# A change to a kernel

A Trainium2 kernel in raw Bass. Each change is traced through the code before it is run; then its result is given, and at the end why.

## The inputs

From the reference program:

~~~python
D_MODEL = 1024
BATCH = 1
SEQ = 1024
DEPTH = 2
DEC_BATCH = 8
DEC_SEQ = 1
PAST_LEN = 1024
PAGE_SIZE = 128
MIX_W = D_MODEL
POOL_W = MIX_W // 2
POOL_WINDOWS = (2, 4, 8, 16)
POOL_GROUPS = len(POOL_WINDOWS)
POOL_GC = POOL_W // POOL_GROUPS
POOL_HIST = max(POOL_WINDOWS) - 1
ATTN_W = MIX_W - POOL_W
HEAD_DIM = 64
VDIM = 2 * HEAD_DIM
N_HEADS = ATTN_W // VDIM
IN_W = POOL_W + 3 * ATTN_W
D_FF = 2816
CONV_W = 3
ROPE_THETA = 10000.0
Q_BLOCK = 128
EPS = 1e-6
kernel_name = "hymba_pool_diffattn_convffn_step"
F32 = jnp.float32
_drawn_inputs = setup_inputs
def setup_inputs(seed: int = 0) -> dict:
    key = jax.random.key(seed)
    ks = jax.random.split(key, 24)
    n = lambda i, shape: jax.random.normal(ks[i], shape, F32)
    n_pages = PAST_LEN // PAGE_SIZE
    n_used = DEC_BATCH * n_pages
    n_pool = n_used + max(1, n_used // 4)
    page_table = jax.random.permutation(ks[0], n_pool)[:n_used].reshape(DEC_BATCH, n_pages).astype(jnp.int32)
    return {
        "x_prompt": n(1, (BATCH, SEQ, D_MODEL)),
        "x_sample": n(2, (DEC_BATCH, DEC_SEQ, D_MODEL)),
        "cache_k": n(3, (DEPTH, n_pool, PAGE_SIZE, N_HEADS, VDIM)),
        "cache_v": n(4, (DEPTH, n_pool, PAGE_SIZE, N_HEADS, VDIM)),
        "state_pool": n(5, (DEPTH, DEC_BATCH, POOL_HIST, POOL_W)),
        "state_conv": n(6, (DEPTH, DEC_BATCH, CONV_W - 1, D_FF)),
        "page_table": page_table,
        "norm1_g": 1.0 + 0.02 * n(7, (DEPTH, D_MODEL)),
        "w_in": n(8, (DEPTH, D_MODEL, IN_W)) * D_MODEL ** -0.5,
        "pool_w": n(9, (DEPTH, POOL_GROUPS, POOL_GC, POOL_GC)) * POOL_GC ** -0.5,
        "pool_scale": 1.0 + 0.1 * n(10, (DEPTH, POOL_W)),
        "lam_q1": 0.1 * n(11, (DEPTH, HEAD_DIM)),
        "lam_k1": 0.1 * n(12, (DEPTH, HEAD_DIM)),
        "lam_q2": 0.1 * n(13, (DEPTH, HEAD_DIM)),
        "lam_k2": 0.1 * n(14, (DEPTH, HEAD_DIM)),
        "subln_g": 1.0 + 0.02 * n(15, (DEPTH, VDIM)),
        "w_out": n(16, (DEPTH, MIX_W, D_MODEL)) * MIX_W ** -0.5,
        "norm2_g": 1.0 + 0.02 * n(17, (DEPTH, D_MODEL)),
        "w_up": n(18, (DEPTH, D_MODEL, 2 * D_FF)) * D_MODEL ** -0.5,
        "conv_w": n(19, (DEPTH, CONV_W, D_FF)) * CONV_W ** -0.5,
        "conv_b": 0.01 * n(20, (DEPTH, D_FF)),
        "w_down": n(21, (DEPTH, D_FF, D_MODEL)) * D_FF ** -0.5,
        "final_g": 1.0 + 0.02 * n(22, (D_MODEL,)),
    }
def setup_inputs(seed=0):
    import zlib
    import numpy as np
    out = dict(_drawn_inputs(seed))
    spreads = {}
    factors = {'subln_g': 4.849, 'conv_b': 21.941, 'final_g': 8.065, 'norm2_g': 2.806}
    for name, (base, spread) in spreads.items():
        noise = np.random.default_rng([zlib.crc32(name.encode()), seed]).standard_normal(out[name].shape)
        drawn = base * np.exp(spread * noise) if base else spread * noise
        out[name] = __import__('jax').numpy.asarray(drawn.astype(out[name].dtype))
    for name, factor in factors.items():
        out[name] = (out[name] * factor).astype(out[name].dtype)
    return out
~~~

## The kernel

This version passes the check below. Parts that the changes do not touch are left out, as marked.

~~~python
import math
from contextlib import ExitStack
import numpy as np
import concourse.bass as bass
from concourse import mybir
F32 = mybir.dt.float32
F32R = mybir.dt.float32r
I32 = mybir.dt.int32
BF16 = mybir.dt.bfloat16
ALU = mybir.AluOpType
ACT = mybir.ActivationFunctionType
AX_X = mybir.AxisListType.X
P = 128
D_MODEL, SEQ, DEPTH, DEC_BATCH = 1024, 1024, 2, 8
PAST_LEN, PAGE_SIZE = 1024, 128
N_PAGES = PAST_LEN // PAGE_SIZE
RUN = 8
# ... lines 18 to 20 left out
N_HEADS, HEAD_DIM = 4, 64
# ... lines 22 to 26 left out
T = SEQ + DEC_BATCH
NT = 3
TW = T // NT
KC = D_MODEL // P
FC = D_FF // P
QT_N = SEQ // P
# ... lines 33 to 37 left out
U_K, U_Q, U_V = (lambda h: 4 + 3 * h), (lambda h: 5 + 3 * h), (lambda h: 6 + 3 * h)
U_O, U_Z, U_FFN = 16, 24, 25
U_LAYER = U_FFN + 3 * FC
CHUNKS, RAW_CHUNKS, CHUNK_AT = 6, 3, 18
# ... lines 42 to 75 left out
def constants():
# ... lines 77 to 83 left out
    put("rowsel", np.tile(np.eye(8), (2, 1)), slice(0, 16))
# ... lines 85 to 97 left out
    half = HEAD_DIM // 2
# ... lines 99 to 106 left out
def hybrid_decoder_kernel(nc, x_prompt, x_sample, cache_k, cache_v, state_pool, state_conv, page_table, w_in, pool_w,
# ... lines 108 to 110 left out
    with ExitStack() as ctx:
        SBUF_AT = [16512]
        def sb(name, shape, dt=F32):
            width = 2 if dt == BF16 else 4
            at = SBUF_AT[0]
            SBUF_AT[0] += -(-math.prod(shape[1:]) * width // 32) * 32
            return nc.alloc_sbuf_tensor_at(name, shape, dt, offset=at)
        def over(name, shape, at, dt=F32):
            return nc.alloc_sbuf_tensor_at(name, shape, dt, offset=at)
        def sem(name):
            return ctx.enter_context(nc.semaphore(name))
# ... lines 122 to 127 left out
        w_lo = sb("w_lo", [P, SLOTS, 1024], F32R)
        CON_AT = SBUF_AT[0]
        con = sb("con", [P, CON_W])
        par = sb("par", [P, DEPTH, P])
        mask = sb("mask", [P, 2, P], BF16)
        stat = sb("stat", [P, 2, 8])
        small = sb("small", [P, 48])
        nrs = sb("nrs", [P, QT_N + 1])
# ... lines 136 to 142 stand in the diff
        lam = sb("lam", [P, 16])
        pages = sb("pages", [P, DEC_BATCH], I32)
        idx = sb("idx", [P, DEPTH * N_HEADS, DEC_BATCH], I32)
        ARENA_AT = SBUF_AT[0]
        arena = sb("arena", [P, 15360])
        assert SBUF_AT[0] <= 229368, SBUF_AT[0]
        def area(at, width):
            return arena[:, at:at + width]
# ... lines 151 to 167 stand in the diff
        sq_buf = (area(9280, PAIRS * 2 * TW), area(12032, PAIRS * 2 * TW))
        pool_b = area(1032, 1167)
        u_ext = (area(4263, 1167), area(5430, 1167))
        pool_a = area(6597, 1167)
        hist = area(7764, 480).rearrange("p (h b j) -> p h b j", h=N_HEADS, b=8)
        pw = area(9280 + 4 * T, 512)
        pool_d = [area(9280 + T * h, T) for h in range(N_HEADS)]
        y_st = [area(2199, T)] + pool_d[:3]
# ... lines 176 to 187 left out
        bank = ctx.enter_context(nc.psum_tensor("bank", [P, 8, 512], F32))
        table_in, rope_in, params_in, lam_in_s, pages_in = (sem("table_in"), sem("rope_in"), sem("params_in"),
                                                            sem("lam_landed"), sem("pages_in"))
        x_in = [sem(f"x_in{i}") for i in range(QT_N + 1)]
        raw_in = [sem(f"raw_landed{i}") for i in range(SLOTS)]
        page_in = [sem(f"page_landed{i}") for i in range(4)]
        pw_in, st_in, sc_in, rot_in = (sem("pool_w_landed"), sem("state_pool_landed"), sem("state_conv_landed"),
                                       sem("rotated_landed"))
        k_out_s, v_out_s, ks_out_s, vs_out_s, u_out_s = (sem("k_stored"), sem("v_stored"), sem("k_sample_stored"),
                                                         sem("v_sample_stored"), sem("u_stored"))
        conv_out_s, pool_copy, y_out = sem("conv_stored"), sem("pool_copied"), sem("y_stored")
        y_spilled, o_spilled = sem("y_spilled"), [sem("o0_spilled"), sem("o1_spilled")]
        bank_full = [sem(f"bank{b}_full") for b in range(8)]
        bank_free = [sem(f"bank{b}_free") for b in range(8)]
        fg_full, fg_free = [sem("ffn0_full"), sem("ffn1_full")], [sem("ffn0_free"), sem("ffn1_free")]
        w_hi_done, w_lo_done = sem("w_hi_done"), sem("w_lo_done")
        chunk_hi, chunk_lo = sem("chunk_hi_done"), sem("chunk_lo_done")
        chunk_in = [sem(f"chunk{c}_landed") for c in range(RAW_CHUNKS, CHUNKS)]
        sq_done, sum_done, hi_done, lo_done = sem("sq_done"), sem("square_sums"), sem("act_hi_done"), sem("act_lo_done")
        norm_rs, norm_diag = sem("norm_rs"), sem("norm_diag")
        d_done, y_sent, roped, qk_done = (sem("pool_d_done"), sem("y_done"), sem("roped"), sem("self_scores"))
        q_spilled, q_spread = sem("q_spilled"), sem("q_spread")
        k_mul, k_red = sem("k_multiplied"), sem("k_reduced")
# ... lines 211 to 217 stand in the diff
                                                        sem("gate_lo_done"))
        dve_step, act_step, lam_sum, lam_exp = sem("dve_step"), sem("act_step"), sem("lam_sum"), sem("lam_exp")
        y_done, acc_done = sem("y_scaled"), sem("acc_done")
        def c_(name, rows=slice(None)):
            a, w = CON[name]
            return con[rows, a:a + w]
# ... lines 224 to 226 left out
        def sl(n, width):
# ... lines 228 to 231 left out
        ident, ones = c_("ident"), c_("ones")
        cos, sin = c_("cos"), c_("sin")
        def cols(t):
            return slice(t * TW, (t + 1) * TW)
        def tile_of(i):
            return cols(T_ORDER[i])
        def block_of(n):
            return (SEQ, DEC_BATCH) if n == QT_N else (ORDER[n] * P, P)
# ... lines 240 to 247 stand in the diff
                return 2 * QT_N - 1 - n
            return n
        USES, USE = [0] * 8, {}
        def claim(pe, name, b):
            USE[name] = (b, USES[b])
            if USES[b]:
                pe.wait_ge(bank_free[b], USES[b])
            USES[b] += 1
            return b
# ... lines 257 to 259 left out
        def full(eng, name):
            b, n = USE[name]
            eng.wait_ge(bank_full[b], n + 1)
            return b
        def freed(eng, name):
            b, n = USE[name]
            eng.wait_ge(bank_free[b], n + 1)
# ... lines 267 to 307 left out
                assert n < U_FFN + 2
                f_full(eng, ffn_use(l, 0, n - U_FFN - 1))
# ... lines 310 to 316 stand in the diff
        spill = nc.dram_tensor("mix_spill", [CHUNKS, P, T], F32).ap()
        q_rows = nc.dram_tensor("q_rows", [DEC_BATCH, P], F32).ap()
# ... lines 319 to 322 left out
        def _(pe):
# ... lines 324 to 328 left out
            for t in range(QT_N + 1):
# ... lines 330 to 335 left out
                ins.then_inc(bank_full[b], 1)
            def sums(ni, i):
# ... lines 338 to 342 left out
                ins.then_inc(bank_full[b], 1)
            def spread(ni, i):
                b = claim(pe, ("spread", ni, i), 7)
                pe.wait_ge(norm_diag, (ni * NT + i) * 2 + 2)
                pe.matmul(bank[:, b, 0:TW], ones, rb[:, tile_of(i)], start=True, stop=True).then_inc(bank_full[b], 1)
# ... lines 348 to 427 left out
            def scores(it, s):
# ... lines 429 to 443 left out
                for c, (b, rows) in enumerate(halves):
                    pe.matmul(last[c], mask[:, 0, :], mask[:, 1, :], start=False, stop=True
                              ).then_inc(bank_full[b], 1)
            def turn_p(it, s, r):
# ... lines 448 to 452 left out
                ins.then_inc(bank_full[b], 1)
            def weigh(it, s):
# ... lines 455 to 463 left out
                ins.then_inc(bank_full[b], 1)
            def turn_out(it, n):
                b = claim(pe, ("to", it, n), 6)
                if n == QT_N:
                    freed(pe, ("so", it))
                    pe.transpose(bank[:, b, 0:8], o_norm8, ident[0:8, 0:8]).then_inc(bank_full[b], 1)
                else:
                    freed(pe, ("o", it, n))
                    pe.transpose(bank[:, b, 0:P], o_norm, ident).then_inc(bank_full[b], 1)
            def turn_v(it, r, b):
                claim(pe, ("vt", it, r), b)
                l, h = it // N_HEADS, it % N_HEADS
                if r == 0:
                    freed(pe, ("g", l, U_V(h), NT - 1))
                for a in range(4):
                    i = 4 * r + a
                    ins = pe.transpose(bank[:, b, a * P:(a + 1) * P], v_T[:, i * P:(i + 1) * P], ident)
# ... lines 481 to 505 stand in the diff
                    freed(pe, ("sw", it))
                for j in range(4):
# ... lines 508 to 515 stand in the diff
                claim(pe, ("so", it), b)
                sel = c_("partsel")
                freed(pe, ("sv", it, 1))
# ... lines 519 to 524 stand in the diff
                    b = claim(pe, ("z", l, i, j), (1, 4)[j % 2])
                    if i == 0 and j == 0:
                        idle(pe, 2)
                        unit_ready(l, U_Z)
                    for a in range(2):
                        m = 2 * j + a
                        for n_, (w, x) in enumerate(((w_hi, act_hi), (w_lo, act_hi), (w_hi, act_lo))):
                            ins = pe.matmul(bank[:, b + a, 0:TW], w_of(w, l, U_Z, m), x[:, KC - 1, tile_of(i)],
                                            start=(n_ == 0), stop=(n_ == 2))
                    ins.then_inc(bank_full[b], 1)
            for l in range(DEPTH):
# ... lines 536 to 540 left out
                ins.then_inc(bank_full[b], 1)
# ... lines 542 to 567 left out
                ins.then_inc(bank_full[b], 1)
# ... lines 569 to 571 left out
                ins.then_inc(bank_full[b], 1)
# ... lines 573 to 576 left out
                pe.matmul(bank[0:16, b, QT_N:QT_N + 1], rb16[:, :], ident[:, 0:1], start=True, stop=True
                          ).then_inc(bank_full[b], 1)
# ... lines 579 to 588 left out
                for h in range(N_HEADS):
                    it = l * N_HEADS + h
                    final = h == N_HEADS - 1
# ... lines 592 to 597 left out
                    for s in range(QT_N):
# ... lines 599 to 601 left out
                        elif not final:
                            scores(it + 1, 0)
                        turn_p(it, s, 0)
                        if s == 7 and not final:
                            small_q(it + 1)
                        take(fill, part)
# ... lines 608 to 613 stand in the diff
                            turn_out(it - 1, QT_N - 1)
                        if s == 0:
                            turn_v(it, 0, 7)
                            turn_v(it, 1, 6)
                            small_v(it)
# ... lines 619 to 627 stand in the diff
                        if s == 7 and not final:
                            small_k(it + 1)
                        if final and s == 0:
                            weigh(it, s)
# ... lines 632 to 637 stand in the diff
                            sample_out(it, next(banks))
                        if not (final and s == 0):
                            weigh(it, s)
# ... lines 641 to 673 left out
                def state_rows(c):
                    pe.wait_ge(sc_in, (l * FC + c + 1) * 16)
                    pe.wait_ge(bank_free[6], T6_FFN[l] + c)
                    pe.matmul(bank[:, 6, 0:16], conv_st[:, :], ident[0:16, 0:16], start=True, stop=True
                              ).then_inc(bank_full[6], 1)
                def new_rows(c):
                    pe.wait_ge(taps0, l * FC + c + 1)
                    pe.wait_ge(bank_free[7], T7_FFN[l] + c)
                    pe.transpose(bank[0:26, 7, 0:P], ext_tail, ident).then_inc(bank_full[7], 1)
# ... lines 683 to 750 left out
        def _(sp):
# ... lines 752 to 779 left out
            def load_chunk(l, c):
# ... lines 781 to 789 left out
                else:
# ... lines 791 to 798 left out
                    sp.dma_start(chunk_buf(l, c), spill[c]).then_inc(chunk_in[c - RAW_CHUNKS], 16)
            def rotate(it, n):
# ... lines 801 to 813 left out
                for a in range(4):
                    to = 32 * (a ^ 1)
                    sp.dma_start(rot[to:to + 32, :], src[32 * a:32 * a + 32, :]).then_inc(rot_in, 16)
            def store_k(it):
                l, h = it // N_HEADS, it % N_HEADS
                for r in range(2):
                    freed(sp, ("kt", it, r))
                sp.dma_start(k_new_prompt[l, 0, :, :, h, :].rearrange("t p d -> p t d"), k_tok).then_inc(k_out_s, 16)
            def spread_q(it):
                l, h = it // N_HEADS, it % N_HEADS
                freed(sp, ("qs", it))
                if it:
# ... lines 826 to 832 stand in the diff
                sp.wait_ge(q_spilled, 16 * (it + 1))
                sp.dma_start(bq[:, 0:1024], q_rows.rearrange("b d -> (b d)").rearrange("(a n) -> a n", a=1)
                             .broadcast_to([P, 1024])).then_inc(q_spread, 16)
            def store_small_k(it):
                l, h = it // N_HEADS, it % N_HEADS
                freed(sp, ("ks", it))
                sp.dma_start(k_new_sample[l, :, 0, h, :], ks_out).then_inc(ks_out_s, 16)
            def store_v(it):
# ... lines 841 to 845 left out
                sp.dma_start(v_new_sample[l, :, 0, h, :], v_dup[0:8, :]).then_inc(vs_out_s, 16)
# ... lines 847 to 850 left out
            def spill_out(it):
                for m in range(QT_N + 1):
                    freed(sp, ("to", it, m))
                sp.dma_start(spill[N_HEADS + it % N_HEADS], q_buf[it % 2]).then_inc(o_spilled[it % N_HEADS], 16)
# ... lines 855 to 963 left out
        def _(pool):
# ... lines 965 to 983 left out
            def rms(it, n):
                pool.wait_ge(att_sq, it * (QT_N + 1) + turn_of(it, n) + 1)
                if n == QT_N:
                    ss, eps = ss8, c_("eps", slice(0, 8))
                else:
                    pool.wait_ge(eps_done, it * QT_N + n + 1)
                    ss, eps = stat[:, n % 2, 6:7], stat[:, n % 2, 3:4]
# ... lines 991 to 1014 left out
            for l in range(DEPTH):
# ... lines 1016 to 1031 left out
                for h in range(N_HEADS):
                    it = l * N_HEADS + h
                    final = h == N_HEADS - 1
# ... lines 1035 to 1095 left out
        def _(act):
            class Steps:
# ... lines 1098 to 1103 left out
                def then(self, ins):
                    act.wait_ge(act_step, self(ins))
# ... lines 1106 to 1117 left out
            def norm(ni, gains, added):
# ... lines 1119 to 1131 left out
                def take_sums(i):
# ... lines 1133 to 1137 left out
                    act.activation(nrs[0:rows, at + 2:at + 3], bank[0:rows, b, 2:3], ACT.Identity,
                                   bias=c_("eps_d", slice(0, rows))).then_inc(bank_free[b], 1)
                def take_rb(i):
                    b = full(act, ("spread", ni, i))
                    act.activation(rb[:, tile_of(i)], bank[:, b, 0:TW], ACT.Copy).then_inc(bank_free[b], 1)
# ... lines 1143 to 1157 left out
            act.dma_start(lam_in[:, :, :].rearrange("p n x -> p (n x)"),
                          lambdas.broadcast_to([P, 4 * DEPTH * HEAD_DIM])).then_inc(lam_in_s, 16)
            act.dma_start(pages[:, :], page_table).then_inc(pages_in, 16)
            def raw(it, name, n, t, dst):
                l = it // N_HEADS
                b = full(act, ("g", l, n, t))
                act.activation(dst[:, cols(t)], bank[:, b, 0:TW], ACT.Copy).then_inc(bank_free[b], 1)
# ... lines 1165 to 1167 left out
            def take_q(it, t):
# ... lines 1169 to 1172 left out
                    act.wait_ge(o_spilled[h - 2], 16 * (l + 1))
                raw(it, "q", U_Q(h), t, q_buf[it % 2])
            def take_v(it, t):
# ... lines 1176 to 1184 stand in the diff
                for r in range(2):
                    b = full(act, ("kt", it, r))
                    if r == 0 and h == 0:
                        act.wait_ge(d_done, (l + 1) * N_HEADS)
                    act.activation(k_tok[:, 4 * r:4 * r + 4, :], bank[:, b, :].rearrange("p (a b) -> p a b", a=4), ACT.Copy
                                   ).then_inc(bank_free[b], 1)
            def take_small_k(it):
# ... lines 1192 to 1195 left out
                act.activation(ks_out, bank[0:8, b, 0:P], ACT.Copy).then_inc(bank_free[b], 1)
            def take_small_v(it):
                l, h = it // N_HEADS, it % N_HEADS
# ... lines 1199 to 1205 stand in the diff
                if it:
                    act.wait_ge(q_spilled, 16 * it)
                act.activation(q_out, bank[0:8, b, 0:P], ACT.Copy).then_inc(bank_free[b], 1)
            def exps(it, s):
# ... lines 1210 to 1213 left out
                act.activation(probs[s % 2][:, 0:width], flat(b0)[:, 0:width], ACT.Exp, bias=st[:, 0:1], scale=-1.0,
                               accum_out=st[:, 4:5]).then_inc(bank_free[b0], 1)
                act.wait_ge(att_bias, it * 2 * QT_N + 2 * s + 2)
                act.activation(flat(b1)[:, 0:width], flat(b1)[:, 0:width], ACT.Exp, bias=st[:, 1:2], scale=-1.0,
                               accum_out=st[:, 5:6]).then_inc(exp1_done, 1)
            def square(it, n):
                if n == QT_N:
                    b = full(act, ("so", it))
                    act.activation(rows_out[0:8, :], bank[0:8, b, 0:P], ACT.Square, accum_out=ss8).then_inc(att_sq, 1)
# ... lines 1223 to 1226 left out
            def take_p(it, s, r):
                n = P * len(rounds(ORDER[s])[r])
                b = full(act, ("p", it, s, r))
                act.activation(a_T[:, r, 0:n], bank[:, b, 0:n], ACT.Copy).then_inc(bank_free[b], 1)
            def take_out(it, n):
# ... lines 1232 to 1235 left out
                if h == N_HEADS - 1:
                    act.activation(act_hi[:, KC - 1, at:at + width], bank[:, b, 0:width], ACT.Copy, scale=gain
                                   ).then_inc(mix_hi_done, 1)
# ... lines 1239 to 1256 stand in the diff
            def chunk_high(l, c):
                if c == 0:
                    unit_used(act, l, U_V(N_HEADS - 1))
                if c < RAW_CHUNKS:
                    landed(act, raw_chunk(l, c))
                elif c < CHUNKS:
                    act.wait_ge(chunk_in[c - RAW_CHUNKS], 16 * (l + 1))
# ... lines 1264 to 1266 left out
                act.activation(act_hi[:, c, :], chunk_buf(l, c), ACT.Copy).then_inc(chunk_hi, 1)
# ... lines 1268 to 1272 left out
            def take_u_rows(l):
                b = full(act, ("ut", l))
                freed(act, ("state", l))
                act.activation(u_rows[0:POOL_HIST, :], bank[0:POOL_HIST, b, :], ACT.Copy).then_inc(bank_free[b], 1)
                b = full(act, ("us", l))
                act.activation(u_rows[32:40, :], bank[0:8, b, :], ACT.Copy).then_inc(bank_free[b], 1)
            for l in range(DEPTH):
# ... lines 1280 to 1296 left out
                if l == 0:
                    act.wait_ge(lam_sum, 1)
                    act.activation(lam[:, 4:8], lam[:, 0:4], ACT.Exp).then_inc(lam_exp, 1)
# ... lines 1300 to 1326 left out
                for h in range(N_HEADS):
                    it = l * N_HEADS + h
# ... lines 1329 to 1334 stand in the diff
                            square(it - 1, QT_N - 1)
                            square(it - 1, QT_N)
                        take_p(it, s, 0)
                        if s == 7 and not final:
                            take_small_q(it + 1)
                        if s + 1 < QT_N or not final:
# ... lines 1341 to 1353 left out
                        if s == 0:
                            take_small_v(it)
                            if h:
                                take_out(it - 1, QT_N)
                            if final:
# ... lines 1359 to 1369 stand in the diff
                        if s == 7 and not final:
                            take_small_k(it + 1)
                        if final:
# ... lines 1373 to 1402 left out
                def conv(c, u):
                    f_freed(act, u)
                    act.activation(conv_c, ext[:, 2:1050], ACT.Identity, bias=p_at("conv_b", l, c),
                                   scale=p_at("conv_w", l, c + 2 * FC)).then_inc(taps0, 1)
                def silu(c):
# ... lines 1408 to 1411 left out
                    act.activation(gate[:, SEQ:T], conv_c[:, 1026:1048:3], ACT.Silu).then_inc(silu_done, 1)
                def store_conv(c):
                    act.wait_ge(bank_full[7], T7_FFN[l] + c + 1)
                    if not (isinstance(c, int) and l * FC + c == 0):
                        act.wait_ge(conv_out_s, (l * FC + c) * 48)
                    act.activation(conv_out, bank[0:26, 7, 0:P], ACT.Copy).then_inc(bank_free[7], 1)
                    act.wait_ge(bank_free[7], T7_FFN[l] + c + 1)
                    act.dma_start(conv_new_prompt[l, 0, :, sl(c * P, P)], conv_out[0:2, :]).then_inc(conv_out_s, 16)
# ... lines 1420 to 1444 left out
            for i in range(NT):
# ... lines 1446 to 1452 left out
                for k in range(KC):
                    act.activation(resid[:, k, tile_of(i)], resid[:, k, tile_of(i)], ACT.Copy,
                                   scale=p_at("final_g", 0, k)).then_inc(y_done, 1)
# ... lines 1456 to 1458 left out
            for i in range(NT):
# ... lines 1460 to 1462 left out
                act.activation(nrs[0:rows, at + 2:at + 3], bank[0:rows, b, 2:3], ACT.Identity,
                               bias=c_("eps_d", slice(0, rows))).then_inc(bank_free[b], 1)
# ... lines 1465 to 1476 left out
        def _(dve):
            class Steps:
# ... lines 1479 to 1484 left out
                def then(self, ins):
                    dve.wait_ge(dve_step, self(ins))
# ... lines 1487 to 1543 left out
            def norm(ni, gains, add_pair):
# ... lines 1545 to 1551 left out
                def tree(i):
                    dve.wait_ge(sq_done, (ni * NT + i + 1) * PAIRS)
                    sq = sq_buf[i % 2]
                    for width in (PAIRS * TW, 2 * TW, TW):
                        ins = dve.tensor_tensor(sq[:, 0:width], sq[:, 0:width], sq[:, width:2 * width], ALU.add)
# ... lines 1557 to 1678 left out
            def combine(it, s):
# ... lines 1680 to 1688 left out
                dve.scalar_tensor_tensor(out=pr, in0=flat(b)[:, 0:width], scalar=st[:, 7:8], in1=pr, op0=ALU.mult,
                                         op1=ALU.add).then_inc(bank_free[b], 1)
                dve.tensor_scalar(st[:, 3:4], st[:, 4:5], VDIM * EPS, st[:, 4:5], ALU.mult, ALU.mult
                                  ).then_inc(eps_done, 1)
            def normalise(it, n):
                dve.wait_ge(att_rms, it * (QT_N + 1) + turn_of(it, n) + 1)
                if n == QT_N:
                    b = USE["so", it][0]
                    dve.tensor_scalar(o_norm8, bank[0:8, b, 0:P], ss8, None, ALU.mult).then_inc(bank_free[b], 1)
# ... lines 1698 to 1701 left out
            def mix_low(l, n):
# ... lines 1703 to 1705 left out
                dve.scalar_tensor_tensor(out=act_lo[:, KC - 1, at:at + width], in0=bank[:, b, 0:width],
                                         scalar=p_at("subln_g", l, 0),
                                         in1=act_hi[:, KC - 1, at:at + width].bitcast(F32),
                                         op0=ALU.mult, op1=ALU.subtract).then_inc(bank_free[b], 1)
            def k_sum(it, b):
                dve.wait_ge(k_mul, it * DEC_BATCH + b + 1)
                src = page[:, b % 4, :, :].rearrange("p j (c d) -> p j c d", c=2)
                dve.tensor_reduce(s_score[:, :, b, :].rearrange("p c j -> p j c"), src, AX_X, ALU.add
                                  ).then_inc(k_red, 1)
            def take_v(it, r):
# ... lines 1716 to 1718 left out
                    if it % N_HEADS == 0:
                        dve.wait_ge(u_out_s, 32 * (it // N_HEADS + 1))
                b = full(dve, ("vt", it, r))
# ... lines 1722 to 1737 stand in the diff
                rows = resid[:, m, cols(t)]
                dve.tensor_tensor(rows, bank[:, b, 0:TW], rows, ALU.add).then_inc(bank_free[b], 1)
            def chunk_low(l, c):
                dve.wait_ge(chunk_hi, l * (CHUNKS + 1) + c + 1)
                dve.tensor_tensor(act_lo[:, c, :], chunk_buf(l, c), act_hi[:, c, :].bitcast(F32), ALU.subtract
                                  ).then_inc(chunk_lo, 1)
            for l in range(DEPTH):
                def add_down(i, j):
                    if l:
# ... lines 1747 to 1749 left out
                        dve.tensor_tensor(rows, grp(u[0])[:, 0:2, :], rows, ALU.add).then_inc(fg_free[u[0]], 1)
# ... lines 1751 to 1762 left out
                for h in range(N_HEADS):
                    it = l * N_HEADS + h
                    final = h == N_HEADS - 1
                    for s in range(QT_N):
                        after = (it, s + 1) if s + 1 < QT_N else (it + 1, 0)
                        follows = s + 1 < QT_N or not final
# ... lines 1769 to 1775 stand in the diff
                            normalise(it - 1, QT_N - 1)
                            normalise(it - 1, QT_N)
                        if s == 6 and not final:
# ... lines 1779 to 1782 left out
                            take_v(it, 0)
                            take_v(it, 1)
# ... lines 1785 to 1790 stand in the diff
                                chunk_low(l, c)
# ... lines 1792 to 1800 stand in the diff
                        elif s == 6:
                            rope_q_sum(it + 1)
# ... lines 1803 to 1808 left out
                def add_z(i, j):
# ... lines 1810 to 1813 left out
                    dve.tensor_tensor(rows, bank[:, b:b + 2, 0:TW], rows, ALU.add).then_inc(bank_free[b], 1)
                for _ in norm(2 * l + 1, lambda k: p_at("norm2_g", l, k), add_z):
                    pass
                def take_a(c, u):
                    rows = ext[:, 1026:1050].rearrange("p (b j) -> p b j", b=8)
                    dve.wait_ge(bank_full[6], T6_FFN[l] + c + 1)
# ... lines 1820 to 1830 left out
                def taps(c):
                    dve.wait_ge(taps0, l * FC + c + 1)
                    dve.scalar_tensor_tensor(out=conv_c, in0=ext[:, 1:1049], scalar=p_at("conv_w", l, c + FC),
                                             in1=conv_c, op0=ALU.mult, op1=ALU.add).then_inc(tap1, 1)
                    dve.wait_ge(tap1, l * FC + c + 1)
                    dve.scalar_tensor_tensor(out=conv_c, in0=ext[:, 0:1048], scalar=p_at("conv_w", l, c),
                                             in1=conv_c, op0=ALU.mult, op1=ALU.add).then_inc(conv_done, 1)
# ... lines 1838 to 1843 left out
                def low_gate(c, hi, lo):
                    dve.wait_ge(g_hi_done, l * FC + c + 1)
                    dve.tensor_tensor(lo[:, :], gate, hi[:, :].bitcast(F32), ALU.subtract).then_inc(g_lo_done, 1)
# ... lines 1847 to 1878 left out
            def last_tree(i):
                dve.wait_ge(sq_done, (ni * NT + i + 1) * PAIRS)
                sq = sq_buf[i % 2]
                for width in (PAIRS * TW, 2 * TW, TW):
                    ins = dve.tensor_tensor(sq[:, 0:width], sq[:, 0:width], sq[:, width:2 * width], ALU.add)
# ... lines 1884 to 1944 left out
~~~

## The check

Each version is built for the chip and then run in the instruction-level simulator with its race detector on. The run must end, and the outputs must be finite and agree with the reference within bounds. A version can fail by a data race, a semaphore race, a deadlock, NaN or inf, wrong values, a read of memory that it has not written, or a refusal by the build. The simulator fills memory that was never written with NaN and refuses most reads of bytes that still belong to an earlier tile.

## Change 1, to the kernel above

~~~diff
--- before.py
+++ after.py
@@ -136,7 +136,7 @@
         rsv = sb("rsv", [P, QT_N + 1])
         rb16 = sb("rb16", [P, 16])
         rows_out = sb("rows_out", [P, P])
-        v_dup = sb("v_dup", [16, P])
+        v_dup = sb("v_dup", [8, P])
         conv_st = sb("conv_st", [16, P])
         parts_b = sb("parts_b", [P, P])
         utail = sb("utail", [P, 4, 23])
@@ -151,17 +151,19 @@
         q_buf = (area(1032, T), area(2064, T))
         k_buf = (area(0, T), area(3096, T))
         rot = area(4128, T)
-        v_T = area(5160, 1040)
+        v_T = area(5160, T)
         k_tok = area(5160, 1024).rearrange("p (a b) -> p a b", a=QT_N)
         v_tok = area(6200, 1024).rearrange("p (a b) -> p a b", a=QT_N)
         a_T = area(7224, 1024).rearrange("p (a b) -> p a b", a=2)
         bq = area(8248, T)
-        soft = bq[0:16, 0:1025]
+        soft = bq[:, 0:144].rearrange("p (c b j) -> p c b j", c=2, b=8)
+        soft_min, soft_sum, soft_row = bq[:, 144:160], bq[:, 160:176], bq[0:16, 176:177]
+        soft_diag, soft_own = bq[0:16, 184:200], bq[:, 280:296]
+        wts = bq[:, 200:272].rearrange("p (j b) -> p j b", j=RUN + 1)
         probs = (area(9280, 1024), area(10304, 512))
         page = area(10816, 4096).rearrange("p (s t d) -> p s t d", s=4, t=RUN)
         o_norm, o_norm8 = area(14912, P), area(15040, P)[0:8]
         junk = area(15168, P)
-        wts = area(15296, 64)
         parts_a = con[:, CON["causal"][0]:CON["causal"][0] + P]
         s_score = parts_b[:, :].rearrange("p (c b j) -> p c b j", c=2, b=8)
         rb = area(8248, T)
@@ -211,7 +213,9 @@
         att_bias, exp1_done, eps_done, att_sq, att_rms = (sem("att_bias"), sem("exp1_done"), sem("att_eps"),
                                                           sem("att_squares"), sem("att_rms"))
         mix_hi_done, rms_sum = sem("mix_hi_done"), sem("rms_sum")
-        soft_bias, soft_exp, soft_sel = sem("soft_bias"), sem("soft_exp_done"), sem("soft_sel")
+        soft_min_done, soft_diag_done = sem("soft_min_done"), sem("soft_diag_done")
+        soft_exp, soft_sum_done = sem("soft_exp_done"), sem("soft_sum_done")
+        diag8_done = sem("self_weights_done")
         idx_ready, par_ready = sem("idx_ready"), sem("par_ready")
         ext_done, taps0, tap1, conv_done = sem("ext_done"), sem("tap2_done"), sem("tap1_done"), sem("conv_done")
         silu_done, scaled_done, g_hi_done, g_lo_done = (sem("silu_done"), sem("gate_scaled"), sem("gate_hi_done"),
@@ -240,8 +244,7 @@
         u_hist = [u[:, 1039:1167].rearrange("p (b j) -> p b j", b=8) for u in u_ext]
         q_out, ks_out, conv_out = rows_out[32:40, :], rows_out[64:72, :], rows_out[96:122, :]
         qk8, comp8 = small[:, 0:8], small[:, 8:24].rearrange("p (c b) -> p c b", c=2)
-        sel8, diag8 = small[0:16, 24:32], small[0:16, 32:40]
-        soft_m, soft_l, ss8 = small[0:16, 40:41], small[0:16, 41:42], small[0:8, 42:43]
+        diag8, ss8 = small[0:8, 32:40], small[0:8, 42:43]
         neg_lam = [lam[:, 10 + l:11 + l] for l in range(DEPTH)]
         def turn_of(it, n):
             if it % N_HEADS == N_HEADS - 1 and n >= QT_N - 1:
@@ -310,7 +313,7 @@
         def chunk_buf(l, c):
             if c < RAW_CHUNKS:
                 return w_raw[:, raw_chunk(l, c) % SLOTS, :]
-            return (rot, k_buf[0], v_T[:, 0:T], q_buf[0])[c - RAW_CHUNKS]
+            return (rot, k_buf[0], v_T, q_buf[0])[c - RAW_CHUNKS]
         def slot_of(l, n):
             return (l * U_LAYER + n) % SLOTS
         N_POOL = cache_k.shape[0] // (DEPTH * N_HEADS * GROUPS)
@@ -481,25 +484,22 @@
                 ins.then_inc(bank_full[b], 1)
             def small_v(it):
                 b = claim(pe, ("vs", it), 6)
-                pe.transpose(bank[0:16, b, 0:P], v_T[:, SEQ:T + 8], ident).then_inc(bank_full[b], 1)
-            def turn_sample_scores(it):
-                for r in range(2):
-                    b = claim(pe, ("ss", it, r), 7 - r)
-                    if r == 0:
-                        pe.wait_ge(k_red, (it + 1) * DEC_BATCH)
-                    for a in range(4):
-                        ins = pe.transpose(bank[0:16, b, a * P:(a + 1) * P], s_score[:, :, :, 4 * r + a], ident)
-                    ins.then_inc(bank_full[b], 1)
-                b = claim(pe, ("ss", it, 2), 7)
+                pe.transpose(bank[0:8, b, 0:P], v_T[:, SEQ:T], ident).then_inc(bank_full[b], 1)
+            def turn_minima(it):
+                b = claim(pe, ("sm", it), 6)
+                pe.wait_ge(soft_min_done, it + 1)
+                pe.transpose(bank[0:16, b, 0:P], soft_min, ident).then_inc(bank_full[b], 1)
+            def spread_minima(it):
+                b = claim(pe, ("sl", it), 6)
                 pe.wait_ge(qk_done, it + 1)
-                pe.matmul(bank[0:16, b, 0:1], comp8, ones[:, 0:1], start=True, stop=True).then_inc(bank_full[b], 1)
-            def sample_weights(it):
+                pe.matmul(bank[:, b, 16:32], ones, comp8, start=True, stop=True)
+                pe.wait_ge(soft_diag_done, it + 1)
+                pe.matmul(bank[:, b, 0:16], ones[0:16, :], soft_diag, start=True, stop=True
+                          ).then_inc(bank_full[b], 1)
+            def spread_sums(it):
                 b = claim(pe, ("sw", it), 6)
-                pe.wait_ge(soft_sel, it + 1)
-                for j in range(N_PAGES):
-                    ins = pe.matmul(bank[:, b, j * 8:j * 8 + 8], soft[:, j * P:(j + 1) * P], sel8,
-                                    start=True, stop=True)
-                ins.then_inc(bank_full[b], 1)
+                pe.wait_ge(soft_sum_done, it + 1)
+                pe.matmul(bank[:, b, 0:16], ones, soft_sum, start=True, stop=True).then_inc(bank_full[b], 1)
             def sample_values(it, half):
                 b = claim(pe, ("sv", it, half), 6)
                 if half == 0:
@@ -508,8 +508,8 @@
                     page_landed(pe, it, DEC_BATCH + 4 * half + j)
                 for t in range(RUN):
                     for j in range(4):
-                        at = t * 8 + 4 * half + j
-                        ins = pe.matmul(bank[32 * j:32 * j + 1, b, 0:P], wts[:, at:at + 1], page[:, j, t, :],
+                        at = 4 * half + j
+                        ins = pe.matmul(bank[32 * j:32 * j + 1, b, 0:P], wts[:, t, at:at + 1], page[:, j, t, :],
                                         start=(t == 0), stop=(t == RUN - 1))
                 ins.then_inc(bank_full[b], 1)
             def sample_out(it, b):
@@ -519,6 +519,7 @@
                 pe.matmul(bank[0:8, b, 0:P], sel[:, 0:8], parts_a, start=True, stop=False)
                 pe.matmul(bank[0:8, b, 0:P], sel[:, 8:16], parts_b[:, :], start=False, stop=False)
                 freed(pe, ("vs", it))
+                pe.wait_ge(diag8_done, it + 1)
                 pe.matmul(bank[0:8, b, 0:P], diag8, v_dup[:, :], start=False, stop=True).then_inc(bank_full[b], 1)
             def z_tile(l, i):
                 for j in range(PAIRS):
@@ -608,6 +609,8 @@
                         if len(rounds(ORDER[s])) > 1:
                             turn_p(it, s, 1)
                         take(fill, part)
+                        if s == 5:
+                            spread_sums(it)
                         if s >= 1:
                             turn_out(it, s - 1)
                         elif h:
@@ -619,9 +622,8 @@
                             if h:
                                 turn_out(it - 1, QT_N)
                         if s == 4:
-                            turn_sample_scores(it)
+                            turn_minima(it)
                         if s == 5:
-                            sample_weights(it)
                             if not final:
                                 turn_k(it + 1, 0, 6)
                                 turn_k(it + 1, 1, 7)
@@ -632,6 +634,8 @@
                         if s == 5:
                             sample_values(it, 0)
                         take(fill, counts[s] - 2 * part)
+                        if s == 4:
+                            spread_minima(it)
                         if s == 6:
                             sample_values(it, 1)
                         if s == 7:
@@ -826,7 +830,8 @@
                     sp.wait_ge(q_spread, 16 * it)
                 sp.dma_start(q_rows, q_out).then_inc(q_spilled, 16)
                 if h:
-                    full(sp, ("sw", it - 1))
+                    full(sp, ("sv", it - 1, 1))
+                    sp.wait_ge(diag8_done, it)
                 else:
                     full(sp, ("rsv", l))
                     sp.wait_ge(d_done, (l + 1) * N_HEADS)
@@ -1176,9 +1181,6 @@
                 l, h = it // N_HEADS, it % N_HEADS
                 if t == 0:
                     act.wait_ge(k_out_s, 16 * (it + 1))
-                if t == NT - 1:
-                    b = full(act, ("g", l, U_V(h), t))
-                    step(act.activation(v_T[:, T:T + 8], bank[:, b, TW - 8:TW], ACT.Copy))
                 raw(it, "v", U_V(h), t, v_T)
             def take_k_tok(it):
                 l, h = it // N_HEADS, it % N_HEADS
@@ -1199,7 +1201,7 @@
                 b = full(act, ("vs", it))
                 if it:
                     act.wait_ge(vs_out_s, 16 * it)
-                act.activation(v_dup[:, :], bank[0:16, b, 0:P], ACT.Copy, scale=rsv[0:16, QT_N:QT_N + 1]
+                act.activation(v_dup[:, :], bank[0:8, b, 0:P], ACT.Copy, scale=rsv[0:8, QT_N:QT_N + 1]
                                ).then_inc(bank_free[b], 1)
             def take_small_q(it):
                 b = full(act, ("qs", it))
@@ -1239,18 +1241,9 @@
                 else:
                     act.activation(q_buf[it % 2][:, at:at + width], bank[:, b, 0:width], ACT.Copy, scale=gain
                                    ).then_inc(bank_free[b], 1)
-            def take_sample_scores(it):
-                for r in range(2):
-                    b = full(act, ("ss", it, r))
-                    act.activation(soft[:, 512 * r:512 * r + 512], bank[0:16, b, :], ACT.Copy).then_inc(bank_free[b], 1)
-                b = full(act, ("ss", it, 2))
-                act.activation(soft[:, PAST_LEN:PAST_LEN + 1], bank[0:16, b, 0:1], ACT.Copy).then_inc(bank_free[b], 1)
             def soft_exps(it):
-                act.wait_ge(soft_bias, it + 1)
-                act.activation(soft, soft, ACT.Exp, bias=soft_m, scale=-1.0, accum_out=soft_l).then_inc(soft_exp, 1)
-            def take_weights(it):
-                b = full(act, ("sw", it))
-                act.activation(wts, bank[:, b, 0:64], ACT.Copy).then_inc(bank_free[b], 1)
+                freed(act, ("sl", it))
+                act.activation(soft, soft, ACT.Exp, scale=-1.0).then_inc(soft_exp, 1)
             def take_values(it, half):
                 b = full(act, ("sv", it, half))
                 act.activation((parts_a, parts_b[:, :])[half], bank[:, b, 0:P], ACT.Copy).then_inc(bank_free[b], 1)
@@ -1329,6 +1322,8 @@
                     final = h == N_HEADS - 1
                     for s in range(QT_N):
                         after = (it, s + 1) if s + 1 < QT_N else (it + 1, 0)
+                        if s == 5:
+                            soft_exps(it)
                         if s >= 1:
                             square(it, s - 1)
                         elif h:
@@ -1359,11 +1354,7 @@
                                 for c in range(3, CHUNKS + 1):
                                     chunk_high(l, c)
                             split_hi(l, U_V(h + 1))
-                        if s == 4:
-                            take_sample_scores(it)
-                            soft_exps(it)
                         if s == 5:
-                            take_weights(it)
                             if not final:
                                 take_k_tok(it + 1)
                             take_values(it, 0)
@@ -1722,16 +1713,45 @@
                 dve.tensor_tensor(v_tok[:, 4 * r:4 * r + 4, :], bank[:, b, :].rearrange("p (a b) -> p a b", a=4),
                                   rsv[:, 4 * r:4 * r + 4].rearrange("p (a b) -> p a b", b=1).broadcast_to([P, 4, P]),
                                   ALU.mult).then_inc(bank_free[b], 1)
-            def soft_max(it):
-                freed(dve, ("ss", it, 2))
-                dve.tensor_reduce(soft_m, soft, AX_X, ALU.min).then_inc(soft_bias, 1)
+            def soft_minima(it):
+                dve.wait_ge(k_red, (it + 1) * DEC_BATCH)
+                dve.tensor_reduce(soft_min, s_score.rearrange("p c b j -> p (c b) j"), AX_X, ALU.min
+                                  ).then_inc(soft_min_done, 1)
+            def soft_least(it):
+                b = full(dve, ("sm", it))
+                dve.tensor_reduce(soft_row, bank[0:16, b, 0:P], AX_X, ALU.min).then_inc(bank_free[b], 1)
+                freed(dve, ("sm", it))
+                dve.tensor_scalar(soft_diag, ident[0:16, 0:16], soft_row, None, ALU.mult).then_inc(soft_diag_done, 1)
+            def soft_shift(it):
+                b = full(dve, ("sl", it))
+                past, least = bank[:, b, 0:16], bank[:, b, 32:48]
+                step.then(dve.tensor_copy(soft_own, bank[:, b, 16:32]))
+                step.then(dve.tensor_tensor(least, past, soft_own, ALU.min))
+                step.then(dve.tensor_tensor(soft.rearrange("p c b j -> p (c b) j")[:, :, 0:RUN],
+                                       s_score.rearrange("p c b j -> p (c b) j"),
+                                       least.rearrange("p (n a) -> p n a", a=1).broadcast_to([P, 16, RUN]),
+                                       ALU.subtract))
+                dve.tensor_tensor(soft.rearrange("p c b j -> p (c b) j")[:, :, RUN], soft_own, least,
+                                  ALU.subtract).then_inc(bank_free[b], 1)
+            def soft_sums(it):
+                dve.wait_ge(soft_exp, it + 1)
+                dve.tensor_reduce(soft_sum, soft.rearrange("p c b j -> p (c b) j")[:, :, 0:RUN], AX_X, ALU.add
+                                  ).then_inc(soft_sum_done, 1)
             def soft_weights(it):
                 l = it // N_HEADS
-                dve.wait_ge(soft_exp, it + 1)
-                step.then(dve.reciprocal(soft_l, soft_l))
-                step.then(dve.tensor_scalar(sel8, c_("rowsel", slice(0, 16)), soft_l, lam[0:16, 8 + l:9 + l], ALU.mult,
-                                            ALU.mult))
-                dve.tensor_scalar(diag8, sel8, soft[:, PAST_LEN:PAST_LEN + 1], None, ALU.mult).then_inc(soft_sel, 1)
+                b = full(dve, ("sw", it))
+                total, ratio = bank[:, b, 0:16], bank[:, b, 16:32].rearrange("p (c b a) -> p c b a", c=2, a=1)
+                second = bank[:, b, 64:136].rearrange("p (j b) -> p j b", b=8)
+                step.then(dve.tensor_tensor(total, total, soft.rearrange("p c b j -> p (c b) j")[:, :, RUN], ALU.add))
+                step.then(dve.reciprocal(bank[:, b, 16:32], total))
+                step.then(dve.tensor_scalar(bank[:, b, 24:32], bank[:, b, 24:32], neg_lam[l], None, ALU.mult))
+                step(dve.tensor_tensor(second.rearrange("p j b -> p b j"), soft[:, 1, :, :],
+                                       ratio[:, 1].broadcast_to([P, 8, RUN + 1]), ALU.mult))
+                step.then(dve.tensor_tensor(wts.rearrange("p j b -> p b j"), soft[:, 0, :, :],
+                                            ratio[:, 0].broadcast_to([P, 8, RUN + 1]), ALU.mult))
+                dve.tensor_tensor(wts, wts, second, ALU.add).then_inc(bank_free[b], 1)
+                freed(dve, ("sw", it))
+                dve.tensor_tensor(diag8, ident[0:8, 0:8], wts[0:8, RUN, :], ALU.mult).then_inc(diag8_done, 1)
             def add_out(l, n):
                 m, t = divmod(n, NT)
                 b = full(dve, ("g", l, U_O + m, t))
@@ -1769,7 +1789,7 @@
                         if follows:
                             maxima(*after)
                         if s == 5:
-                            soft_weights(it)
+                            soft_sums(it)
                         if s >= 1:
                             normalise(it, s - 1)
                         elif h:
@@ -1785,6 +1805,9 @@
                         if final and s >= 1:
                             for n in slices_in(s, FILL_OUT, SLICE_OUT, 0):
                                 add_out(l, n)
+                        if s == 5:
+                            soft_weights(it)
+                        if final and s >= 1:
                             mix_low(l, s - 1)
                         if final and s == 0:
                             for c in range(CHUNKS + 1):
@@ -1792,9 +1815,11 @@
                         for b in ((0, 1), (2, 3), (4,), (5, 6), (7,), (), (), ())[s]:
                             k_sum(it, b)
                         if s == 4:
+                            soft_minima(it)
+                            soft_least(it)
                             if not final:
                                 rope_k(it + 1)
-                            soft_max(it)
+                            soft_shift(it)
                         if final:
                             for n in slices_in(s, FILL_OUT, SLICE_OUT, 1):
                                 add_out(l, n)
~~~

### Trace

1. The hunks, in order.
- `v_dup` becomes `[8, P]`.
- `v_T` becomes `area(5160, T)`. `soft` and its helpers move to parts of `bq`, and `wts` moves from `area(15296, 64)` to `bq[:, 200:272]`.
- Semaphores `soft_bias`, `soft_sel` go; `soft_min_done`, `soft_diag_done`, `soft_sum_done`, `diag8_done` come.
- `sel8`, `soft_m`, `soft_l` go; `diag8` becomes `small[0:8, 32:40]`.
- `chunk_buf` names `v_T` whole.
- PE: `turn_minima`, `spread_minima`, `spread_sums` on bank 6 replace the score transposes (banks 7, 6) and `sample_weights`; `sample_values` indexes `wts[:, t, at:at+1]`; `sample_out` waits on `diag8_done`.
- PE schedule: `turn_minima` mid s=4, `spread_minima` at the end of s=4, `spread_sums` in s=5 before `turn_out`.
- SP: `spread_q` waits on `sv` full and `diag8_done`.
- ACT: the extra `v_T` copy goes, `v_dup` takes 8 rows, `soft_exps` opens s=5, `take_weights` goes.
- DVE: `soft_minima`, `soft_least`, `soft_shift`, `soft_sums` and a new `soft_weights`.

2. Layout in `bq`, per partition: `soft` 0–143 (2·8·9 = 144), `soft_min` 144–159, `soft_sum` 160–175, `soft_row` 176, `soft_diag` 184–199, `wts` 200–271 (9·8 = 72), `soft_own` 280–295. None overlap and all are below 1032. `v_T` covers 5160–6191 and `v_tok` starts at 6200. The seven allocations keep their bytes per partition, so space does not change.

3. Is `bq` still being read as q when `soft_min` lands? `soft_minima` waits `k_red >= (it + 1) * DEC_BATCH`, which is 8 for it=0. Each `k_sum` waits `k_mul`, the end of the multiplication that uses the spread q. The eighth `k_sum` is issued in s=4 just before, since the tuple lists (7,) there. Thus all multiplications are over, and the DMA that filled `bq` is behind them.

4. Can the next `spread_q` overwrite `soft` or `wts` too early? For h>0 it now has `full(sp, ("sv", it - 1, 1))` and `sp.wait_ge(diag8_done, it)`. For it=1 that is `diag8_done >= 1`, from it=0. The first covers PE's last read of `wts` (t up to 7); the second covers DVE's read of `wts[0:8, RUN, :]`. Every other `soft` reader precedes that through `soft_exp`, `sl`, `sw`. At h=0 the wait is on the layer's `rsv` and `d_done`, a whole FFN later.

5. Minimum by hand. `soft_min` is [128,16]; its transpose fills `bank[0:16, 6, 0:128]`. `soft_least` reduces to [16,1], waits for its own `bank_free` through `freed(dve, ("sm", it))`, and then scales the identity into `soft_diag`. `ones[0:16, :]` as stationary gives sum over k of diag[k,n] = row minimum n on all 128 partitions. `ones` against `comp8` sums the self scores on every partition, in columns 16–31. The two matmuls have disjoint columns and each is start and stop. The second `start=True` clears only bits, which loses no data because nothing later accumulates; the Trainium skill's PSUM page says that `first_mm` clears bits, not data.

6. Operand legality of the new DVE work. The same page allows one PSUM tensor input per VectorE instruction and warns that a second reads as zeros. `least`: `past` PSUM, `soft_own` SBUF. `soft`: `s_score` SBUF, `least` PSUM. Own column: `soft_own` SBUF, `least` PSUM. `total`: PSUM plus `soft`. `second` and `wts`: `soft` SBUF times `ratio` PSUM. The last addition: `wts` SBUF, `second` PSUM. Copying columns 16–31 into `soft_own` is what keeps `least` legal. PSUM outputs are fp32, and SBUF pairs start at partition 0.

7. DVE dependencies. `step.then` waits `dve_step` after each producer. The bare `step(...)` of `second` is followed by a `step.then` whose higher count covers it as well. The final `wts` addition increments `bank_free`; `diag8` waits on that by `freed(dve, ("sw", it))`. Every same-engine read in these helpers has a semaphore.

8. Values. `soft` holds s − least for 8 past entries and the own entry, all 144 columns written before `ACT.Exp` with scale −1, so exponents are at most 0. `soft_sums` adds only `0:RUN` per partition, the `ones` matmul adds partitions, and the own term is added once. Columns 24–31, the c=1 half, take `neg_lam[l]`. `diag8` is the diagonal of own weights, matching 8 rows of `v_dup`. The old version used `lam[0:16, 8 + l]`; its definition is left out, but the name `neg_lam` fits the c=1 sign. `wts[p, t, b]` agrees with the old column t·8+b.

9. Does `parts_b` survive as `s_score`? `take_values(it, 1)` overwrites it on ACT in s=6. ACT has passed `freed(act, ("sl", it))` by then, and `soft_shift`'s score read was waited on before its freeing instruction. For the next head, `k_sum` at s=0 follows `normalise(it-1, QT_N)`, which depends on `so`, PE's last reader of `parts_b` and `diag8`.

10. Bank 6 and stalls in s=5. PE issues `spread_sums` before `turn_out(it, 4)`, whose claim needs `soft_weights` done. DVE runs `soft_sums`, `normalise(it, 4)`, the first `add_out` slice, then `soft_weights`, and only afterwards `mix_low(l, 4)`, which needs that `turn_out`. ACT's `soft_exps` comes before `square(it, 4)`, so `normalise` is not starved. The split of the `final and s >= 1` block avoids a circle there, provided slice 0 holds only units PE issued before `spread_sums`; `slices_in` is left out.

11. Stalls in s=4. PE takes the remaining fill before `spread_minima`; DVE's `soft_shift` precedes slice 1 of `add_out`. Could the fill need a bank that only slice 1 frees? That would deadlock for the final head. The fill banks, `counts` and `slices_in` are left out, so this stays open. For other heads the V/K/Q raw copies are on ACT, which blocks on `sl` only at the start of s=5. `soft_least` needs only `turn_minima`, which precedes the fill.

12. Removed waits. The old SP wait on `sw` is replaced by stronger ones. ACT's `full` on `sw` guarded only its copy. PE's `freed(pe, ("sw", it))` before `sample_values` remains and now follows DVE's write of `wts`. `freed(pe, ("vs", it))` remains for `v_dup`, with `diag8_done` added. With the extra `v_T` columns gone, `small_v` reads `SEQ:T`, which the ordinary `raw` copies write. `comp8` is now read later in s=4, but `soft_shift` waits for that matmul and DVE's `rope_q_sum(it + 1)` comes at s=6.

13. Weighing: the printed lines show no fault. The riskiest new access is the reuse of `bq` for the weights, closed by `full(sp, ("sv", it - 1, 1))` with `sp.wait_ge(diag8_done, it)`. The remaining risk is a circular wait in s=4 or s=5 of the final head, resting on unseen fill counts. The forecast is a pass.

Verdict before the run: it passes the check (chance of passing: 75 in 100).

### Result

The version passed the check. It also gave the right result on a Trainium2 chip.

## Why change 1 passed

A near version deadlocked:

~~~text
DeadlockException: Deadlock detected!
simulate(): machine quiescent with 19 timeline(s) still parked — deadlock:
  core 0 I-10314: parked on SemWait { wait: SyncWait { sync_type: semaphore, id: 142, ant_name: Some("bank6_full"), wait_mode: sem_ge_imm, wait_value: Some(121), wait_reg: None }, receive_overhead_ns: 8 }
  core 0 I-11685: parked on SemWait { wait: SyncWait { sync_type: semaphore, id: 142, ant_name: Some("bank6_full"), wait_mode: sem_ge_imm, wait_value: Some(120), wait_reg: None }, receive_overhead_ns: 8 }
[cut]
~~~

From that version to this one:

~~~diff
--- before.py
+++ after.py
@@ -1806,4 +1806,7 @@
                             for n in slices_in(s, FILL_OUT, SLICE_OUT, 0):
                                 add_out(l, n)
+                        if s == 5:
+                            soft_weights(it)
+                        if final and s >= 1:
                             mix_low(l, s - 1)
                         if final and s == 0:
@@ -1818,6 +1821,4 @@
                                 rope_k(it + 1)
                             soft_shift(it)
-                        if s == 5:
-                            soft_weights(it)
                         if final:
                             for n in slices_in(s, FILL_OUT, SLICE_OUT, 1):
~~~

The change was most easily broken by the order of bank 6 in the last head at s=5. PE issues `spread_sums(it)`, then `turn_out(it, s - 1)`, then `sample_values(it, 0)`, and each claims bank 6. `claim` waits for `bank_free` of the previous use, so `turn_out` cannot start until `soft_weights` frees the sums with its last `wts` addition.

DVE runs in issue order, so `soft_weights(it)` must come before `mix_low(l, s - 1)`, which consumes that `turn_out`. The line `if s == 5: soft_weights(it)`, placed ahead of the second `if final and s >= 1:`, ensures this.

In the near version `soft_weights` stood after `soft_shift`, hence behind `mix_low`: `mix_low` needed the `turn_out`, and the `turn_out` needed `soft_weights`. The message shows two parked waits on `bank6_full`, for 120 and 121. Likely 120 is ACT's wait for the `turn_out` result, and 121 is GpSimd's wait for `sample_values(it, 0)`, the next use; the message names neither engine. Only the order differs between the versions. Heads that are not final skip `mix_low`.

The rule comes from the code: `claim` makes a bank's next use wait for its release. The chip gave the right result in its own run.

The trace in hindsight. Step 10 decided it: it set `soft_weights` before `mix_low(l, 4)` and said that the split block avoids a circle, which is exactly what the near version's run confirms. Step 13 ranked the `bq` reuse as the riskiest access; that is closed as quoted, but the near version failed on the bank order, which it kept only as a remaining risk. Steps 10 and 11 left the fill counts and `slices_in` open, as those lines are left out; the passing run settles that no circular wait arises there. Step 8 guessed `neg_lam` from its name; the correct values settle it.

To carry over. When a change adds a use of a shared PSUM bank ahead of an existing one, check on the in-order engine that frees the new use that its release is issued before any wait for the later use, the last head's extra work included.
